# A change to a kernel

A Trainium2 kernel in Tile. Each change is traced through the code before it is run; then its result is given, and at the end why.

## The reference

~~~python
import math
import jax, jax.numpy as jnp
from jax import lax
import numpy as np
D_MODEL = 1024
BATCH = 1
SEQ = 1024
DEPTH = 2
N_MIXERS = 2
EXPAND = 2
BRANCH_WIDTH = EXPAND * D_MODEL
MEM_HEADS = 4
MEM_HEAD_DIM = 128
MEM_WIDTH = MEM_HEADS * MEM_HEAD_DIM
MIX_WIDTH = BRANCH_WIDTH - MEM_WIDTH
MEM_TOKENS = 256
DA_QK_DIM = 64
DA_V_DIM = 2 * DA_QK_DIM
DA_HEADS = MIX_WIDTH // DA_V_DIM
Q_BLOCK = 128
ROPE_THETA = 10000.0
POOL_WINDOWS = (2, 4, 8, 16)
N_POOL_GROUPS = len(POOL_WINDOWS)
POOL_GROUP_WIDTH = MIX_WIDTH // N_POOL_GROUPS
N_ATTN_LAYERS = (DEPTH + 1) // 2
N_POOL_LAYERS = DEPTH // 2
ATTN_IN_WIDTH = 3 * MIX_WIDTH + MEM_WIDTH + BRANCH_WIDTH
POOL_IN_WIDTH = MIX_WIDTH + MEM_WIDTH + BRANCH_WIDTH
POS_OFFSET_MAX = 1024
EPS = 1e-6
kernel_name = 'hybrid_diffattn_multiscale_pool_memcross'
def rms_norm(x, g):
    xf = x.astype(jnp.float32)
    y = xf * lax.rsqrt(jnp.mean(xf * xf, axis=-1, keepdims=True) + EPS)
    return (y * g.astype(jnp.float32)).astype(x.dtype)
def rope_tables(positions, dim):
    inv = ROPE_THETA ** (-jnp.arange(0, dim, 2, dtype=jnp.float32) / dim)
    ang = positions.astype(jnp.float32)[..., None] * inv
    ang = jnp.concatenate([ang, ang], axis=-1)
    return jnp.cos(ang), jnp.sin(ang)
def apply_rotary(x, cos, sin):
    x1, x2 = jnp.split(x, 2, axis=-1)
    rot = jnp.concatenate([-x2, x1], axis=-1)
    return (x.astype(jnp.float32) * cos + rot.astype(jnp.float32) * sin).astype(x.dtype)
def lambda_init_fn(layer_idx):
    return 0.8 - 0.6 * math.exp(-0.3 * layer_idx)
def diff_attention(u, positions, lam, subln_g, lambda_init):
    B, S, _ = u.shape
    q, k, v = jnp.split(u, 3, axis=-1)
    q = q.reshape(B, S, DA_HEADS, 2, DA_QK_DIM)
    k = k.reshape(B, S, DA_HEADS, 2, DA_QK_DIM)
    v = v.reshape(B, S, DA_HEADS, DA_V_DIM)
    cos, sin = rope_tables(positions, DA_QK_DIM)
    cos = cos[:, :, None, None, :]
    sin = sin[:, :, None, None, :]
    q = apply_rotary(q, cos, sin)
    k = apply_rotary(k, cos, sin)
    lf = lam.astype(jnp.float32)
    lam_full = jnp.exp(jnp.sum(lf[0] * lf[1])) - jnp.exp(jnp.sum(lf[2] * lf[3])) + lambda_init
    nb = S // Q_BLOCK
    qb = q.reshape(B, nb, Q_BLOCK, DA_HEADS, 2, DA_QK_DIM).transpose(1, 0, 2, 3, 4, 5)
    kpos = jnp.arange(S)
    scale = DA_QK_DIM ** -0.5
    def block(args):
        q_blk, start = args
        s = jnp.einsum('bqhmd,bkhmd->bhmqk', q_blk, k).astype(jnp.float32) * scale
        qpos = start + jnp.arange(Q_BLOCK)
        mask = kpos[None, :] <= qpos[:, None]
        s = jnp.where(mask, s, -jnp.inf)
        p = jax.nn.softmax(s, axis=-1)
        w = p[:, :, 0] - lam_full * p[:, :, 1]
        return jnp.einsum('bhqk,bkhe->bqhe', w.astype(v.dtype), v)
    starts = jnp.arange(nb) * Q_BLOCK
    o = lax.map(block, (qb, starts))
    o = o.transpose(1, 0, 2, 3, 4).reshape(B, S, DA_HEADS, DA_V_DIM)
    o = rms_norm(o, subln_g) * (1.0 - lambda_init)
    return o.reshape(B, S, MIX_WIDTH)
def multiscale_pool(u, w_group, scale):
    B, S, _ = u.shape
    uf = u.astype(jnp.float32)
    groups = jnp.split(uf, N_POOL_GROUPS, axis=-1)
    t_count = jnp.arange(1, S + 1)
    outs = []
    for ug, win in zip(groups, POOL_WINDOWS):
        c = jnp.cumsum(ug, axis=1)
        lag = jnp.concatenate([jnp.zeros((B, win, ug.shape[-1]), jnp.float32), c[:, :S - win]], axis=1)
        cnt = jnp.minimum(t_count, win).astype(jnp.float32)[None, :, None]
        outs.append((c - lag) / cnt - ug)
    pooled = jnp.stack(outs, axis=2).astype(u.dtype)
    mixed = jnp.einsum('bsgc,gcd->bsgd', pooled, w_group)
    return mixed.reshape(B, S, MIX_WIDTH) * scale
def memory_attention(q_mem, mem_n, w_kv):
    B, S, _ = q_mem.shape
    kv = jnp.einsum('bmd,de->bme', mem_n, w_kv)
    k, v = jnp.split(kv, 2, axis=-1)
    q = q_mem.reshape(B, S, MEM_HEADS, MEM_HEAD_DIM)
    k = k.reshape(B, MEM_TOKENS, MEM_HEADS, MEM_HEAD_DIM)
    v = v.reshape(B, MEM_TOKENS, MEM_HEADS, MEM_HEAD_DIM)
    s = jnp.einsum('bshd,bmhd->bhsm', q, k).astype(jnp.float32) * (MEM_HEAD_DIM ** -0.5)
    p = jax.nn.softmax(s, axis=-1).astype(v.dtype)
    o = jnp.einsum('bhsm,bmhd->bshd', p, v)
    return o.reshape(B, S, MEM_WIDTH)
def setup_inputs(seed: int = 0) -> dict:
    key = jax.random.key(seed)
    ks = jax.random.split(key, 16)
    f32 = jnp.float32
    x = jax.random.normal(ks[0], (BATCH, SEQ, D_MODEL), f32)
    mem = jax.random.normal(ks[1], (BATCH, MEM_TOKENS, D_MODEL), f32)
    offsets = jax.random.randint(ks[2], (BATCH, 1), 0, POS_OFFSET_MAX, dtype=jnp.int32)
    positions = (offsets + jnp.arange(SEQ, dtype=jnp.int32)[None, :]).astype(jnp.int32)
    ln_g = 1.0 + 0.02 * jax.random.normal(ks[3], (DEPTH, D_MODEL), f32)
    attn_w_in = jax.random.normal(ks[4], (N_ATTN_LAYERS, D_MODEL, ATTN_IN_WIDTH), f32) * D_MODEL ** -0.5
    attn_lambda = 0.1 * jax.random.normal(ks[5], (N_ATTN_LAYERS, 4, DA_QK_DIM), f32)
    attn_subln_g = 1.0 + 0.02 * jax.random.normal(ks[6], (N_ATTN_LAYERS, DA_V_DIM), f32)
    pool_w_in = jax.random.normal(ks[7], (N_POOL_LAYERS, D_MODEL, POOL_IN_WIDTH), f32) * D_MODEL ** -0.5
    pool_w_group = jax.random.normal(ks[8], (N_POOL_LAYERS, N_POOL_GROUPS, POOL_GROUP_WIDTH, POOL_GROUP_WIDTH), f32) * POOL_GROUP_WIDTH ** -0.5
    pool_scale = 1.0 + 0.02 * jax.random.normal(ks[9], (N_POOL_LAYERS, MIX_WIDTH), f32)
    mem_norm_g = 1.0 + 0.02 * jax.random.normal(ks[10], (D_MODEL,), f32)
    mem_w_kv = jax.random.normal(ks[11], (DEPTH, D_MODEL, 2 * MEM_WIDTH), f32) * D_MODEL ** -0.5
    w_out = jax.random.normal(ks[12], (DEPTH, BRANCH_WIDTH, D_MODEL), f32) * BRANCH_WIDTH ** -0.5
    final_g = 1.0 + 0.02 * jax.random.normal(ks[13], (D_MODEL,), f32)
    return {'x': x, 'mem': mem, 'positions': positions, 'ln_g': ln_g,
            'attn_w_in': attn_w_in, 'attn_lambda': attn_lambda, 'attn_subln_g': attn_subln_g,
            'pool_w_in': pool_w_in, 'pool_w_group': pool_w_group, 'pool_scale': pool_scale,
            'mem_norm_g': mem_norm_g, 'mem_w_kv': mem_w_kv, 'w_out': w_out, 'final_g': final_g}
def reference(x, mem, positions, ln_g, attn_w_in, attn_lambda, attn_subln_g,
              pool_w_in, pool_w_group, pool_scale, mem_norm_g, mem_w_kv, w_out, final_g):
    h = x
    mem_n = rms_norm(mem, mem_norm_g)
    for i in range(DEPTH):
        hn = rms_norm(h, ln_g[i])
        j = i // N_MIXERS
        if i % N_MIXERS == 0:
            proj = jnp.einsum('bsd,de->bse', hn, attn_w_in[j])
            u = proj[..., :3 * MIX_WIDTH]
            q_mem = proj[..., 3 * MIX_WIDTH:3 * MIX_WIDTH + MEM_WIDTH]
            gate = proj[..., 3 * MIX_WIDTH + MEM_WIDTH:]
            y = diff_attention(u, positions, attn_lambda[j], attn_subln_g[j], lambda_init_fn(i))
        else:
            proj = jnp.einsum('bsd,de->bse', hn, pool_w_in[j])
            u = proj[..., :MIX_WIDTH]
            q_mem = proj[..., MIX_WIDTH:MIX_WIDTH + MEM_WIDTH]
            gate = proj[..., MIX_WIDTH + MEM_WIDTH:]
            y = multiscale_pool(u, pool_w_group[j], pool_scale[j])
        m = memory_attention(q_mem, mem_n, mem_w_kv[i])
        z = jnp.concatenate([y, m], axis=-1) * jax.nn.silu(gate)
        h = h + jnp.einsum('bse,ed->bsd', z, w_out[i])
    return rms_norm(h, final_g)
_drawn_inputs = setup_inputs
def setup_inputs(seed=0):
    import zlib
    import numpy as np
    out = dict(_drawn_inputs(seed))
    spreads = {}
    factors = {'ln_g': 2.925,
     'attn_subln_g': 6.533,
     'pool_scale': 7.1,
     'mem_norm_g': 8.0,
     'final_g': 2.74}
    for name, (base, spread) in spreads.items():
        noise = np.random.default_rng([zlib.crc32(name.encode()), seed]).standard_normal(out[name].shape)
        drawn = base * np.exp(spread * noise) if base else spread * noise
        out[name] = __import__('jax').numpy.asarray(drawn.astype(out[name].dtype))
    for name, factor in factors.items():
        out[name] = (out[name] * factor).astype(out[name].dtype)
    return out
~~~

## The kernel

This version passes the check below. Parts that the changes do not touch are left out, as marked.

~~~python
import math
from contextlib import ExitStack
import numpy as np
import concourse.bacc as bacc
import concourse.bass as bass
import concourse.tile as tile
from concourse import mybir
from concourse.bass_utils import run_bass_kernel_spmd
F32 = mybir.dt.float32
F32R = mybir.dt.float32r
BF16 = mybir.dt.bfloat16
I32 = mybir.dt.int32
# ... lines 13 to 15 left out
DRAM = bass.MemoryType.DRAM
AX = mybir.AxisListType.X
P = 128
D = 1024
S = 1024
KT = D // P
HALF = 512
NH = 12
MH = 4
MEM = 256
EPS = 1e-6
# ... lines 27 to 42 left out
class Trunk:
    def __init__(self, tc, a):
        self.tc = tc
        self.nc = tc.nc
        self.a = a
    def build(self):
        tc = self.tc
        self.jobs = []
        self.owed = 0.0
        self.count = 0
# ... lines 53 to 58 stand in the diff
            self.const = ctx.enter_context(tc.tile_pool(name="const", bufs=1))
            self.wpool = ctx.enter_context(tc.tile_pool(name="weights", bufs=2))
            self.hpool = ctx.enter_context(tc.tile_pool(name="hidden", bufs=1))
            self.ps = ctx.enter_context(tc.tile_pool(name="psum", bufs=1, space=PSUM))
            self.dram = ctx.enter_context(tc.tile_pool(name="spill", bufs=1, space=DRAM))
            ctx.enter_context(tc.manual_schedule(engines={mybir.EngineType.PE}))
            self.setup()
            self.plan()
            self.stream = self.run_jobs()
            with tc.tile_pool(name="scale", bufs=1, reuse_waits="tile") as pool:
# ... lines 69 to 74 left out
    def tb(self, name):
        return self.ps.tile([P, HALF], F32, tag="t", bufs=2, name=name)
# ... lines 77 to 86 left out
    def load_split(self, wf, name, cols=D, dve=0, parts=1):
# ... lines 88 to 91 left out
        for lo in range(0, cols, n):
            nc.scalar.copy(wh[:, lo : lo + n], wf[:, lo : lo + n])
            for eng, c in ((nc.vector, slice(lo, lo + dve)), (nc.gpsimd, slice(lo + dve, lo + n))):
                if c.stop > c.start:
                    eng.tensor_tensor(wl[:, c], wf[:, c], wh[:, c].bitcast(F32), op=ALU.subtract)
        return wh, wl
    def mm3(self, out, sh, sl, mh, ml, first, last, more=False):
        nc = self.nc
        nc.tensor.matmul(out, sh, mh, start=first, stop=False, skip_group_check=more)
        nc.tensor.matmul(out, sh, ml, start=False, stop=False, skip_group_check=more)
        nc.tensor.matmul(out, sl, mh, start=False, stop=last, skip_group_check=more)
    def step(self, n):
        self.owed += n
        while self.owed >= 1:
            self.owed -= 1
            self.count += 1
            if next(self.stream, None) is None:
                self.owed = 0
                return
    def step_to(self, n):
        self.step(max(0, n - self.count - self.owed))
    def mark(self, name):
        def run(w):
            self.marks.add(name)
            yield True
        self.jobs.append((lambda: None, run))
        self.between(lambda: None)
    def between(self, fn):
        def run(w):
            fn()
            return iter(())
        self.jobs.append((lambda: None, run))
    def drain(self, name):
        while name not in self.marks:
            if next(self.stream, None) is None:
                break
            self.count += 1
        assert name in self.marks
        self.owed = 0.0
    def run_jobs(self):
        jobs = self.jobs
        w = jobs[0][0]()
        for i, (_, run) in enumerate(jobs):
# ... lines 135 to 137 left out
    def projection(self, src, name, evac, halves=(1, 0)):
# ... lines 139 to 141 left out
        self.jobs.append((lambda: self.load_w(src, name), run))
    def projection_pair(self, specs, first, second):
        held = []
        def load(src, name):
            w = self.load_w(src, name)
            held.append(w)
# ... lines 148 to 156 left out
        for (src, name, _), run in zip(specs, (run_first, run_second)):
            self.jobs.append((lambda src=src, name=name: load(src, name), run))
    def project(self, w, half, name, evac, bank=None):
        wh, wl = w
        out = (bank or self.pj)(f"{name}{half}")
        for k in range(KT):
            c = slice(k * P, (k + 1) * P)
# ... lines 164 to 170 left out
    def rsqrt_small(self, pool, ms, n, tag, rest=None):
        x = pool.tile([P, n], F32, tag=f"rsx{tag}", name=f"rsx{tag}")
        self.nc.vector.tensor_scalar(x, ms if rest is None else rest, EPS, None, op0=ALU.add)
        if rest is not None:
            self.nc.vector.tensor_tensor(x, x, ms, op=ALU.add)
        return self.newton(pool, x, n, tag)
    def newton(self, pool, x, n, tag):
        nc = self.nc
        yi = pool.tile([P, n], I32, tag=f"rsy{tag}", name=f"rsy{tag}")
        u = pool.tile([P, n], F32, tag=f"rsu{tag}", name=f"rsu{tag}")
        nc.vector.tensor_scalar(
            yi, x.bitcast(I32), -0.5, 1597463007.0, op0=ALU.mult, op1=ALU.add
        )
        y = yi.bitcast(F32)
        for _ in range(3):
            nc.vector.tensor_tensor(u, x, y, op=ALU.mult)
            nc.vector.scalar_tensor_tensor(u, u, -0.5, y, op0=ALU.mult, op1=ALU.mult)
            nc.vector.scalar_tensor_tensor(y, u, 1.5, y, op0=ALU.add, op1=ALU.mult)
        return y
    def mean_square(self, sqs, ones, n, name, bank=None):
        nc = self.nc
        out = (bank or self.tb)(name)
        for j in range(n):
            for i, sq in enumerate(sqs):
                nc.tensor.matmul(
                    out[:, j : j + 1], sq[:, j * P : (j + 1) * P], ones,
# ... lines 197 to 199 left out
    def diagonals(self, pool, r, n, tag, eng=None):
# ... lines 201 to 205 left out
        nc.vector.tensor_tensor(rl, r, rh.bitcast(F32), op=ALU.subtract)
        idb = self.ident.unsqueeze(1).to_broadcast([P, n, P])
        ds = []
        for part in (rh.bitcast(F32), rl):
            d = pool.tile([P, n, P], F32R, tag=f"bd{tag}", bufs=2, name=f"bd{tag}")
            eng.tensor_tensor(
                d, idb, part.unsqueeze(2).to_broadcast([P, n, P]), op=ALU.mult
            )
            ds.append(d)
        return ds
    def spread(self, ds, n, name):
        out = self.tb(name)[:, : n * P]
        for i, d in enumerate(ds):
            self.nc.tensor.matmul(
                out, self.ones_r, d.rearrange("p a b -> p (a b)"), start=(i == 0), stop=(i == 1)
# ... lines 221 to 224 left out
    def setup(self):
        nc, tc, a, const = self.nc, self.tc, self.a, self.const
        self.coef = const.tile([P, 2], F32, name="coef")
# ... lines 228 to 230 left out
        self.ident = cst[:, 0:P]
# ... lines 232 to 240 left out
        self.pscale = const.tile([P, NH], F32, name="pscale")
        nc.vector.tensor_scalar(self.pscale, g[:, 33:45], 0.5, None, op0=ALU.mult)
        self.ones_r = const.tile([P, P], F32R, name="ones_r")
        nc.scalar.activation(self.ones_r, self.ident, AF.Copy, scale=0.0, bias=1.0)
        self.inv_d = const.tile([P, 1], F32, name="inv_d")
        nc.vector.memset(self.inv_d, 1.0 / D)
        nc.scalar.activation(self.coef[:, 0:1], self.inv_d, AF.Sin)
        self.inv_v = const.tile([P, 1], F32, name="inv_v")
        nc.vector.memset(self.inv_v, 1.0 / P)
        self.z_dram = [
            [self.dram.tile([P, S], F32, name=f"z_{l}_{t}") for t in range(16)] for l in range(2)
        ]
        self.h_dram = [self.dram.tile([P, S], F32, name=f"h_{d}") for d in range(KT)]
        self.mq_dram = [
# ... lines 255 to 264 stand in the diff
            for l in range(2)
        ]
        self.mv_dram = [
            [self.dram.tile([P, HALF], F32, name=f"mv_{l}_{m}") for m in range(2)]
            for l in range(2)
        ]
    def prologue(self, pool):
        nc, a = self.nc, self.a
        xs = {}
        raw = []
        sums = [[], []]
        w = {}
        held = []
        def load_x(half, c):
            x = pool.tile([P, 2, HALF], F32, tag="eb", bufs=5, name=f"xf{half}{c}")
            nc.sync.dma_start(x, a["x"][half, :, 2 * c : 2 * c + 2, :])
            xs[half, 2 * c], xs[half, 2 * c + 1] = x[:, 0, :], x[:, 1, :]
        def hidden(half, ks):
            for d in ks:
# ... lines 284 to 290 stand in the diff
            def evac(half, out):
                fn = (self.query_evac, self.key_evac)[which]
                held.append((half, lambda: fn(0, self.qkv[0][which])(half, out)))
            for _ in self.project(w[which], half, f"{'qk'[which]}0", evac, bank):
                pass
        def spread(half):
            self.keep_spread(half)
            cols = slice(half * HALF, (half + 1) * HALF)
            c, s, r = (t[:, cols] for t in (self.cosr, self.sinr, self.rsb))
# ... lines 300 to 303 left out
            for h, fn in held:
                if h == half:
                    fn()
        load_x(1, 0)
        raw.append(self.load_dma(a["w_in0"][NH], "k0", parts=2))
        for c in range(1, 4):
            load_x(1, c)
        raw.append(self.load_dma(a["w_in0"][0], "q0"))
# ... lines 312 to 328 left out
        self.count = 4 * KT
    def memory_jobs(self, l):
# ... lines 331 to 335 left out
        def key(h):
            def run(w):
                wh, wl = w
                out = self.pj(f"mk{l}{h}")[:, :MEM]
                for k in range(KT):
                    c = slice(k * P, (k + 1) * P)
# ... lines 342 to 349 left out
            self.jobs.append((lambda: load(a["w_mk"][l, h], f"mk{l}{h}"), run))
        outs = []
        def value(kk):
            def run(w):
# ... lines 354 to 356 left out
                for m in range(2):
                    for k2 in range(2):
                        k = 2 * kk + k2
                        c = slice(k2 * HALF, (k2 + 1) * HALF)
                        t = slice(m * P, (m + 1) * P)
# ... lines 362 to 371 left out
            self.jobs.append((lambda: load(a["w_mv"][l, kk], f"mv{l}{kk}"), run))
        return key, value
    def load_memory(self):
        nc, a, sp = self.nc, self.a, self.kpool
        mf = sp.tile([P, KT, MEM], F32, name="mf")
# ... lines 377 to 380 left out
        for k in range(KT):
            h = sp.tile([P, MEM], F32R, name=f"mh{k}")
            l = sp.tile([P, MEM], F32R, name=f"ml{k}")
            gk = self.mem_g[:, k : k + 1]
            nc.scalar.activation(h, mf[:, k, :], AF.Copy, scale=gk)
            nc.vector.scalar_tensor_tensor(
                l, mf[:, k, :], gk, h.bitcast(F32), op0=ALU.mult, op1=ALU.subtract
            )
            self.mh.append(h)
            self.ml.append(l)
# ... lines 391 to 394 left out
        while n > 1:
            n //= 2
            nc.vector.tensor_tensor(mf[:, :n], mf[:, :n], mf[:, n : 2 * n], op=ALU.add)
        self.msq = mf[:, 0]
    def mem_means(self):
        ms = self.mean_square([self.msq], self.inv_d, 2, "ms_mem")
        with self.tc.high_priority(offset=SOON):
            self.rsm = self.rsqrt_small(self.kpool, ms, 2, "m")
            self.mem_diag = self.diagonals(self.kpool, self.rsm, 2, "m", self.nc.vector)
    def mem_spread(self):
        self.rsmb = self.kpool.tile([P, MEM], F32, name="rsmb")
        self.nc.scalar.copy(self.rsmb, self.spread(self.mem_diag, 2, "bcm"))
    def new_hidden(self, half, d, x, g):
# ... lines 408 to 412 left out
        nc.vector.scalar_tensor_tensor(l, x, gd, h.bitcast(F32), op0=ALU.mult, op1=ALU.subtract)
        self.hh[half][d] = h
        self.hl[half][d] = l
    def accumulate_square(self, pool, x, sums, d, name, tags, alone=False, by=None, add=None):
        nc = self.nc
        alone = alone and d == KT - 1
        tag, bufs = tags[0] if d == 0 else tags[1] if alone else tags[2]
        t = pool.tile([P, HALF], F32, tag=tag, bufs=bufs, name=f"ssq{name}")
        if by:
            by.tensor_tensor(t, x, x, op=ALU.mult)
        else:
            nc.scalar.activation(t, x, AF.Square)
        if d == 0 or alone:
            sums.append(t)
        else:
            (add or nc.gpsimd).tensor_tensor(sums[0], sums[0], t, op=ALU.add)
    def row_means(self, pool, sums, half, rest=None):
        ms = self.mean_square(sums, self.inv_d, 4, f"ms_h{half}", self.tb if rest is None else self.pj)
        with self.tc.high_priority(offset=SOON):
            self.row_rs = self.rsqrt_small(pool, ms, 4, "h", rest)
    def row_spread(self, half):
        bc = self.tb(f"bc_h{half}")
        for j in range(4):
            self.nc.tensor.matmul(
                bc[:, j * P : (j + 1) * P], self.row_rs[:, j : j + 1].to_broadcast([P, P]),
                self.ident, start=True, stop=True,
            )
        return bc
    def keep_spread(self, half, out=None):
        out = self.rsb[:, half * HALF : (half + 1) * HALF] if out is None else out
        self.nc.scalar.copy(out, self.row_spread(half))
        return out
    def rope_tables(self, sp):
        nc, a, cst = self.nc, self.a, self.cst
        n4 = S // 4
        pi = sp.tile([P, n4], I32, tag="wtl", bufs=2, name="pos_i")
        nc.gpsimd.dma_start(pi, a["positions"])
        ang, n = (
            sp.tile([P, n4], F32, tag="wth", bufs=2, name=f"angle{i}") for i in range(2)
        )
        trig = sp.tile([P, 2, n4], F32, tag="wtl", bufs=2, name="trig")
# ... lines 454 to 456 left out
        nc.vector.tensor_scalar(n, ang, INV2PI, MAGIC, op0=ALU.mult, op1=ALU.add)
        nc.vector.tensor_scalar(n, n, -MAGIC, None, op0=ALU.add)
        for part, x, out in ((C1, ang, ang), (C2, ang, ang), (C3, ang, s)):
            nc.vector.scalar_tensor_tensor(out, n, -part, x, op0=ALU.mult, op1=ALU.add)
        nc.vector.tensor_scalar(n, s, 0.5 * math.pi, -2.0 * math.pi, op0=ALU.is_gt, op1=ALU.mult)
        nc.vector.scalar_tensor_tensor(c, s, 0.5 * math.pi, n, op0=ALU.add, op1=ALU.add)
        nc.vector.tensor_scalar(trig, trig, 3.1415925, -3.1415925, op0=ALU.min, op1=ALU.max)
        nc.scalar.activation(trig, trig, AF.Sin)
        nc.sync.dma_start(self.trig_dram.rearrange("b f w t -> (b f) w t"), trig)
        for c in range(4):
            for w in range(2):
                nc.sync.dma_start(
                    self.trig[32 * c : 32 * c + 32, w, :].rearrange("p (b t) -> p b t", b=4),
                    self.trig_dram[:, :, w, :].rearrange("b f t -> f b t"),
# ... lines 471 to 481 stand in the diff
        sums = self.const.tile([P, 2], F32, name="lam_sums")
        nc.vector.reduce_sum(sums, prod, axis=AX)
        nc.scalar.activation(sums, sums, AF.Exp)
        nc.vector.memset(self.coef[:, 0:1], 1.0)
        nc.vector.tensor_tensor(self.coef[:, 1:2], sums[:, 1:2], sums[:, 0:1], op=ALU.subtract)
        nc.vector.tensor_scalar(
            self.coef[:, 1:2], self.coef[:, 1:2], -LAMBDA_INIT, None, op0=ALU.add
        )
    def gate_evac(self, get, box, name):
        nc = self.nc
        def evac(half, out):
            pool, bufs, tmp, nt = get()
            cols = slice(half * HALF, (half + 1) * HALF)
# ... lines 495 to 498 left out
            nc.vector.scalar_tensor_tensor(t, th, 1.0, t, op0=ALU.add, op1=ALU.mult)
            box[half] = t
        return evac
    def store_z(self, layer, t, half, z, eng=None):
        (eng or self.nc.sync).dma_start(
            self.z_dram[layer][t][:, half * HALF : (half + 1) * HALF], z
        )
    def mem_query_evac(self, get, layer, m):
        nc = self.nc
        def evac(half, out):
            pool, tag, bufs = get()
            cols = slice(half * HALF, (half + 1) * HALF)
# ... lines 511 to 514 left out
    def mem_query(self, pool, layer, m, half, bufs):
        nc = self.nc
        cols = slice(half * HALF, (half + 1) * HALF)
# ... lines 518 to 520 left out
        nc.scalar.copy(t[:, 0, :], f)
        nc.vector.tensor_tensor(t[:, 1, :], f, t[:, 0, :].bitcast(F32), op=ALU.subtract)
        return t
    def mem_kv(self, pool, layer, h):
# ... lines 525 to 533 left out
        nc.scalar.copy(t[:, 0, :], f)
        nc.vector.tensor_tensor(t[:, 1, :], f, t[:, 0, :].bitcast(F32), op=ALU.subtract)
        return t
    def mem_scores(self, pool, nm, q, kv, bufs):
        nc = self.nc
        st = pool.tile([P, 3, 4], F32, tag="mst", bufs=2, name=f"mst{nm}")
        sc = []
        for b in range(2):
            t = self.sb(f"ms{nm}{b}").rearrange("p (a m) -> p a m", a=2)
            for i in range(2):
                c = slice((2 * b + i) * P, (2 * b + i + 1) * P)
# ... lines 545 to 547 left out
                sc.append(t[:, i, :])
            nc.vector.reduce_max(st[:, 0, 2 * b : 2 * b + 2], t, axis=AX)
        nc.vector.tensor_scalar(st[:, 0, :], st[:, 0, :], -MSCALE, None, op0=ALU.mult)
        e = pool.tile([P, 4, MEM], F32, tag="me", bufs=bufs, name=f"me{nm}")
        for i in range(4):
            nc.scalar.activation(
                e[:, i, :], sc[i], AF.Exp, bias=st[:, 0, i : i + 1], scale=MSCALE,
                accum_out=st[:, 1, i : i + 1],
            )
        nc.vector.reciprocal(st[:, 2, :], st[:, 1, :])
        for i in range(4):
            nc.vector.tensor_scalar(
                e[:, i, :], e[:, i, :], st[:, 2, i : i + 1], 0.5, op0=ALU.mult, op1=ALU.mult
            )
        return e
    def mem_transpose(self, pool, nm, e, j):
        nc = self.nc
        t = self.tb(f"mt{nm}{j}")
        for i in range(4):
            nc.tensor.transpose(
                t[:, i * P : (i + 1) * P], e[:, i, j * P : (j + 1) * P], self.ident
# ... lines 569 to 571 left out
        nc.scalar.copy(wh, t)
        nc.vector.tensor_tensor(wl, t, wh.bitcast(F32), op=ALU.subtract)
        return wh, wl
    def mem_value(self, o, kv, j, w):
        nc = self.nc
        wh, wl = w
        c = slice(MEM + j * P, MEM + (j + 1) * P)
# ... lines 579 to 581 left out
    def mem_units(self, pool, layer, gates, starts, bufs=2):
# ... lines 583 to 594 left out
        def unit(m, half, at):
            nm = f"{layer}{m}{half}"
            def turn(j):
                live[nm, j] = self.mem_transpose(pool, nm, live[nm], j)
            def apply(j):
# ... lines 600 to 603 left out
                if j == 1:
                    z = pool.tile([P, HALF], F32, tag="z", bufs=2, name=f"mz{nm}")
                    nc.vector.tensor_tensor(z, o, gates[m][half], op=ALU.mult)
                    self.store_z(layer, NH + m, half, z)
            def first():
                live[nm] = scores(m, half)
            if half and m < 2:
                events.append((at - 18, lambda: load(m)))
            events.append((at - 9, first))
            for lag, fn, j in ((0, turn, 0), (1, turn, 1), (4, apply, 0), (6, apply, 1)):
                events.append((at + lag, lambda fn=fn, j=j: fn(j)))
        for (m, half), at in zip(units, starts):
            unit(m, half, at)
        base = self.count
        return [(base + at, fn) for at, fn in sorted(events, key=lambda x: x[0])]
    def play(self, events, until=None):
        while events and (until is None or events[0][0] < until):
            at, fn = events.pop(0)
            self.step_to(at)
            fn()
    def rotary(self, pool, half, out, name, scale=1.0):
        nc = self.nc
        cols = slice(half * HALF, (half + 1) * HALF)
# ... lines 627 to 635 left out
        nc.vector.tensor_tensor(f, f, rot, op=ALU.add)
        return f
    def query_evac(self, h, box):
        nc = self.nc
        def evac(half, out):
# ... lines 641 to 644 left out
            lo, hi = slice(0, 64), slice(64, 128)
            for m, own, other in ((0, lo, hi), (1, hi, lo)):
                nc.scalar.copy(t[own, m, :], f[own, :])
                nc.scalar.copy(t[other, m, :], f[own, :])
                nc.vector.tensor_tensor(
                    z[own, m, :], f[own, :], t[own, m, :].bitcast(F32), op=ALU.subtract
# ... lines 651 to 653 left out
    def key_evac(self, h, box):
        nc = self.nc
        def evac(half, out):
# ... lines 657 to 659 left out
            lo, hi = slice(0, 64), slice(64, 128)
            for m, own, other in ((0, lo, hi), (1, hi, lo)):
                nc.scalar.copy(t[own, m, :], f[own, :])
                nc.vector.tensor_tensor(
                    t[other, m, :], f[own, :], t[own, m, :].bitcast(F32), op=ALU.subtract
# ... lines 665 to 667 left out
    def value_evac(self, h, box):
        nc = self.nc
        def evac(half, out):
            pool = self.apool
            cols = slice(half * HALF, (half + 1) * HALF)
            f = pool.tile([P, HALF], F32, tag="rot", bufs=2, name=f"vf{h}{half}")
            nc.vector.tensor_tensor(f, out, self.rsb[:, cols], op=ALU.mult)
            def turn():
                t = self.tb(f"vt{h}{half}")
                for j in range(4):
                    c = slice(j * P, (j + 1) * P)
                    nc.tensor.transpose(t[:, c], f[:, c], self.ident)
                vh = pool.tile([P, HALF], F32R, tag="vh", bufs=3, name=f"vh{h}{half}")
                vl = pool.tile([P, HALF], F32R, tag="vl", bufs=3, name=f"vl{h}{half}")
                nc.scalar.copy(vh, t)
                nc.vector.tensor_tensor(vl, t, vh.bitcast(F32), op=ALU.subtract)
                box[half] = (vh, vl)
            self.turns.append((self.count + 4, turn))
        return evac
    def scores(self, pool, h, i, q, k, st):
        nc = self.nc
        n = (i + 1) * P
        half, off = divmod(i * P, HALF)
        qs = slice(off, off + P)
        size, tag = (S, "eb") if n > HALF else (HALF, "es")
        es = [
# ... lines 694 to 696 left out
        for kh in range(2 if n > HALF else 1):
            lo, hi = kh * HALF, min(n, (kh + 1) * HALF)
            w = slice(0, max(hi - lo, 256))
            sc = [self.sb(f"s{h}{i}{m}{kh}") for m in range(2)]
            for m in range(2):
                for part in range(2):
                    nc.tensor.matmul(
                        sc[m][:, w], q[half][part][:, m, qs], k[kh][:, m, w],
                        start=(part == 0), stop=(part == 1),
                    )
            for m in range(2):
                nc.vector.tensor_tensor_reduce(
                    out=es[m][:, lo:hi], in0=sc[m][:, : hi - lo],
                    in1=self.mask[:, S - n + lo : S - n + hi],
                    scale=1.0, scalar=least[m], op0=ALU.add, op1=ALU.min,
                    accum_out=st[:, kh, m : m + 1],
                )
                least[m] = st[:, kh, m : m + 1]
            self.step(2)
        for m in range(2):
            nc.scalar.activation(
                es[m][:, :n], es[m][:, :n], AF.Exp, bias=least[m], scale=-1.0,
                accum_out=st[:, 2, m : m + 1],
            )
        return es
    def combine(self, i, es, st):
# ... lines 723 to 731 stand in the diff
        )
    def turn_weights(self, pool, h, p, jj, w):
        nc = self.nc
        nm = f"{h}{p}{jj}"
        t = self.tb(f"wt{nm}")
        wh = pool.tile([P, HALF], F32R, tag="wth", bufs=2, name=f"wth{nm}")
        wl = pool.tile([P, HALF], F32R, tag="wtl", bufs=2, name=f"wtl{nm}")
        spans = [(0, HALF)]
# ... lines 740 to 743 left out
        for s in range(2):
            j = 2 * jj + s
            for b in range(2):
# ... lines 747 to 749 left out
                nc.tensor.transpose(t[:, c : c + P], w[b][:, j * P : (j + 1) * P], self.ident)
        with self.tc.high_priority(offset=SOON):
            for lo, hi in spans:
                nc.scalar.copy(wh[:, lo:hi], t[:, lo:hi])
                nc.vector.tensor_tensor(
                    wl[:, lo:hi], t[:, lo:hi], wh[:, lo:hi].bitcast(F32), op=ALU.subtract
                )
        return wh, wl
    def apply_weights(self, p, jj, w, v, o):
# ... lines 759 to 762 left out
        for s in range(2):
            j = 2 * jj + s
            vh, vl = v[j // 4]
            c = slice((j % 4) * P, (j % 4 + 1) * P)
            m = slice(s * 256, s * 256 + 256)
            ops.append((vh[:, c], vl[:, c], wh[:, m], wl[:, m]))
        seq = [(a, c) for a, b, c, d in ops] + [(b, c) for a, b, c, d in ops]
        seq += [(a, d) for a, b, c, d in ops]
        for n, (x, y) in enumerate(seq):
            nc.tensor.matmul(
                out, x, y, start=(jj == 0 and n == 0), stop=(jj == p and n == len(seq) - 1)
            )
# ... lines 775 to 806 stand in the diff
            if kind and kind[0][0] <= self.count:
                kind.pop(0)[1]()
                self.step(1)
    def plan(self):
        a = self.a
        w0, w1 = a["w_in0"], a["w_in1"]
        self.qkv = [({}, {}, {}) for _ in range(NH)]
        self.gates = [[{} for _ in range(16)] for _ in range(2)]
        def qkv(h, which):
            fn = (self.query_evac, self.key_evac, self.value_evac)[which]
            name = f"{'qkv'[which]}{h}"
            self.projection(w0[which * NH + h], name, fn(h, self.qkv[h][which]))
        def gate0(t):
            get = (lambda: (self.apool, 1, "rot", 2)) if t < NH else mget
            self.projection(
                w0[3 * NH + MH + t], f"ga{t}", self.gate_evac(get, self.gates[0][t], f"a{t}")
            )
        def mq0(m):
            get = lambda: (self.apool, "qk", 2) if m < 3 else (self.mpool, "ld", 2)
            self.projection(w0[3 * NH + m], f"mq{m}", self.mem_query_evac(get, 0, m))
        def mget():
            return self.mpool, 2, "tanh", 1
        qkv(0, 2)
        for h in range(1, NH):
# ... lines 831 to 836 left out
        gate0(NH - 1)
        mq0(2)
        self.mark("attn")
        keys, values = zip(*(self.memory_jobs(l) for l in range(2)))
        gate0(NH)
        mq0(3)
        gate0(NH + 1)
# ... lines 844 to 849 left out
        gate0(NH + 2)
# ... lines 851 to 853 left out
        gate0(NH + 3)
# ... lines 855 to 861 left out
    def plan_mixing(self, means0, spread0):
# ... lines 863 to 866 left out
        def mq1(m):
            return w1[NH + m], f"pmq{m}", self.mem_query_keep(m)
        def gate1(t):
            return w1[NH + MH + t], f"pga{t}", self.gate_keep(t)
        def u1(t):
            return w1[t], f"u{t}", self.pooled_keep(t)
        firsts = [self.pair(mq1(m), gate1(NH + m), m < 2) for m in range(MH)]
# ... lines 874 to 877 left out
        for i, p in enumerate(firsts):
# ... lines 879 to 911 left out
    def entry(self, prep, run, fetch=lambda: None):
        n = len(self.entries)
        self.entries.append((prep, fetch))
        boxes = {}
        def load():
            while self.ready < min(n + 4, len(self.entries)):
# ... lines 918 to 930 left out
            return self.box.pop(n)
        self.jobs.append((load, run))
    def split_box(self, box, f, n, by):
        self.nc.scalar.copy(box[:, 0, :n], f)
        by.tensor_tensor(box[:, 1, :n], f, box[:, 0, :n].bitcast(F32), op=ALU.subtract)
# ... lines 936 to 943 left out
    def product(self, p, n, bank=None):
        nc = self.nc
        (src0, name0, evac0), (src1, name1, evac1) = p["specs"]
        nm = f"{name0}_{name1}"
# ... lines 948 to 955 left out
        def prep(box):
# ... lines 957 to 968 left out
            by = nc.vector if n in (6, 3, 5) or p["vector"] or early else nc.gpsimd
# ... lines 970 to 1033 left out
    def slot(self, j, name, dtype=F32R):
        if j < 32:
            half, d, part = 1 - j // 16, j % 16 // 2, "hl"[j % 2]
# ... lines 1037 to 1042 left out
        by.tensor_tensor(l, f, h.bitcast(F32), op=ALU.subtract)
# ... lines 1044 to 1053 left out
        return range(KT) if half else [d for i in range(4) for d in (i, 4 + i)]
# ... lines 1055 to 1060 left out
    def blocks_second(self, bc):
# ... lines 1062 to 1072 left out
        def sub(out, a, b):
            return lambda i: v.tensor_tensor(out(i), a(i), b(i), op=ALU.subtract)
# ... lines 1075 to 1113 left out
    def attention_layer(self):
# ... lines 1115 to 1117 left out
        with tc.tile_pool(name="attn", bufs=1, reuse_waits="tile") as pool:
# ... lines 1119 to 1134 left out
            def score_block(h, i):
                q, k, _ = self.qkv[h]
                st = pool.tile([P, 4, 2], F32, tag="st", bufs=4, name=f"st{h}{i}")
                es = self.scores(pool, h, i, q, k, st)
                self.combine(i, es, st)
                ready[h, i] = es[0]
            self.step_to(44)
            score_block(0, 6)
            self.step(3)
# ... lines 1144 to 1147 left out
            self.run_hooks()
            self.step_to(58)
            self.run_hooks()
            self.step_to(60)
            groups = [(h, p, jj) for h in range(NH) for p, jj in order]
            turned = {}
            def turn(k):
                if k < len(groups):
                    h, p, jj = groups[k]
                    pair = [ready[h, 2 * p], ready[h, 2 * p + 1]]
                    turned[k] = self.turn_weights(pool, h, p, jj, pair)
            turn(0)
            o = None
            for k, (h, p, jj) in enumerate(groups):
                g = k % len(order)
                per_step = (64.0 if h + 1 < NH else 40.0) / len(order)
                if o is None:
                    o = self.ps.tile([P, HALF], F32, tag="o", name=f"o{h}{p}")
                turn(k + 1)
                todo = [x for x in ahead.get(g, ()) if h + x[0] < NH]
                self.step(1)
                for dh, i in todo:
                    score_block(h + dh, i)
                self.run_hooks()
                self.step(1)
                self.apply_weights(p, jj, turned.pop(k), self.qkv[h][2], o)
                if jj == p and p in (2, 0):
                    self.step(1)
                    half = p // 2
# ... lines 1177 to 1189 stand in the diff
        box = {}
        def evac(half, bank, more):
            if "u" not in box:
                box["u"] = self.upool.tile([P, PAD + S], F32, tag="u", bufs=2, name=f"u{t}")
                nc.gpsimd.memset(box["u"][:, :PAD], 0.0)
            u = box["u"]
            self.land(u[:, PAD + half * HALF : PAD + (half + 1) * HALF], bank, more)
            box[half] = True
# ... lines 1198 to 1201 left out
            else:
                self.late.append(lambda: pooled(u))
        def pooled(u):
            pool = self.xpool
            s, sh, base = u, 1, 0
            while sh < win:
                nxt = pool.tile([P, PAD + S], F32, tag="ws", bufs=2, name=f"ws{t}_{sh}")
                base += sh
                n = PAD + S - base
                (nc.gpsimd if sh == 1 else nc.vector).tensor_tensor(
                    nxt[:, base:], s[:, base:], s[:, base - sh : base - sh + n], op=ALU.add
                )
                s, sh = nxt, sh * 2
            f = pool.tile([P, PAD + S], F32, tag="ws", bufs=2, name=f"pool{t}")[:, :S]
            nc.vector.scalar_tensor_tensor(
                f, s[:, PAD:], 1.0 / win, u[:, PAD:], op0=ALU.mult, op1=ALU.subtract
# ... lines 1218 to 1221 left out
            nc.vector.tensor_tensor(f[:, :b], e[:, :b], u[:, PAD : PAD + b], op=ALU.subtract)
            ph = pool.tile([P, S], F32R, tag="ph", bufs=2, name=f"ph{t}")
            pl = pool.tile([P, S], F32R, tag="pl", bufs=2, name=f"pl{t}")
            nc.scalar.copy(ph, f)
            nc.vector.tensor_tensor(pl, f, ph.bitcast(F32), op=ALU.subtract)
            self.pooled[t] = (ph, pl)
        return evac
    def group(self, gi, c):
# ... lines 1230 to 1237 left out
        def run(box):
            ph, pl = self.pooled[3 * gi + c]
            if first:
                kinds = (self.tb, self.tb, self.sb, self.sb, self.sb)
                banks = [kind(f"grp{gi}{i}") for i, kind in enumerate(kinds)]
                banks.append(self.ps.tile([P, HALF], F32, tag="o", name=f"grp{gi}5"))
                self.banks[gi] = banks
            for dt in range(3):
                for half in (1, 0):
                    out = self.banks[gi][2 * dt + half]
                    k = slice(dt * P, (dt + 1) * P)
                    cols = slice(half * HALF, (half + 1) * HALF)
# ... lines 1250 to 1252 left out
                    if c == 2:
                        t = 3 * gi + dt
                        z = self.xpool.tile([P, HALF], F32, tag="z", bufs=2, name=f"pz{t}{half}")
                        nc.vector.scalar_tensor_tensor(
                            z, out, self.pscale[:, t : t + 1], self.gates[1][t][half],
                            op0=ALU.mult, op1=ALU.mult,
                        )
                        self.store_z(1, t, half, z, nc.scalar if gi == 3 else nc.sync)
                    yield True
        self.entry(prep, run, fetch)
    def pool(self, name):
        return self.tc.tile_pool(name=name, bufs=1, reuse_waits="tile")
    def memory_layer(self):
# ... lines 1266 to 1272 stand in the diff
                self.load_memory()
                self.play(units, base + 128)
                self.drain("memory")
            self.play(units)
            self.drain("mem0")
    def other_layers(self):
        self.nraw = 0
        self.box = {}
        self.hid = {}
        self.late = []
        with self.pool("blocks") as self.h2pool, self.pool("boxes") as self.spool:
            with self.pool("ev") as self.epool:
                with self.pool("out0") as self.opool:
                    self.drain("out0")
                with self.pool("u") as self.upool:
                    with self.pool("mem1") as self.mpool:
                        units = self.mem_units(
                            self.mpool, 1, self.gates[1][NH:], [30, 47, 39, 70, 63, 92, 85, 106],
# ... lines 1291 to 1293 left out
                    with self.pool("mix") as self.xpool:
                        for fn in self.late:
                            fn()
# ... lines 1297 to 1300 left out
    def out_jobs(self, layer):
# ... lines 1302 to 1309 left out
        def banks_of(r, half):
# ... lines 1311 to 1313 left out
            if r == 1:
                return [self.sb(f"ob{nm}{i}") for i in range(3)] + [self.tb(f"ob{nm}3")]
            return [self.tb(f"oc{nm}0"), self.ps.tile([P, HALF], F32, tag="o", name=f"oc{nm}1")]
        def operand(half, r, t):
# ... lines 1318 to 1330 left out
            nc.scalar.copy(z[:, 0, :], zf)
            nc.vector.tensor_tensor(
                z[:, 1, :], zf, z[:, 0, :].bitcast(F32), op=ALU.subtract
            )
            return z
        def chunk(half, r, kk):
            cols = slice(half * HALF, (half + 1) * HALF)
# ... lines 1338 to 1343 left out
            def run(got):
# ... lines 1345 to 1350 left out
                for k2, i in pairs:
                    if layer == 1 and half == 0 and widx == 15 and (k2, i) == pairs[-1]:
                        hs["rest"] = self.mean_square(ssum[0], self.inv_d, 4, "ms_rest")
                    c = slice((k2 * nd + i) * P, (k2 * nd + i + 1) * P)
# ... lines 1355 to 1363 left out
            self.jobs.append((load, run))
        def finish(half, d, bank):
            pool = self.opool
            cols = slice(half * HALF, (half + 1) * HALF)
# ... lines 1368 to 1381 left out
            nc.vector.tensor_tensor(h, bank, r, op=ALU.add)
            last = half == 0 and d > 4
            self.accumulate_square(
                pool, h, ssum[half], d, nm, (("ssum", 1), ("ssum_", 1), ("sqt", 2)),
                alone=layer == 1 and half == 0,
                add=nc.vector if last else None,
# ... lines 1388 to 1396 left out
        def spread(half):
# ... lines 1398 to 1406 left out
            if half:
                bc = self.opool.tile([P, HALF], F32, tag="bc", name="bcf")
                eng, by = nc.gpsimd, self.keep_spread(half, bc)
            else:
                eng, by = nc.vector, self.row_spread(half)
# ... lines 1412 to 1415 left out
        for half in (1, 0):
# ... lines 1417 to 1426 left out
def kernel(**inputs):
    f = {k: np.asarray(v) for k, v in inputs.items()}
    def rows(v, n):
# ... lines 1430 to 1485 left out
~~~

## The check

Each version is built for the chip and then run in the instruction-level simulator with its race detector on. The run must end, and the outputs must be finite and agree with the reference within bounds. A version can fail by a data race, a semaphore race, a deadlock, NaN or inf, wrong values, a read of memory that it has not written, or a refusal by the build. The simulator fills memory that was never written with NaN and refuses most reads of bytes that still belong to an earlier tile. Tile gives a tile its slot at its first write; tiles of one tag take their slots in the order in which the code first writes them, while other ready work may be reordered; a deadlock over slots is found when the kernel is built.

## Change 1, to the kernel above

~~~diff
--- before.py
+++ after.py
@@ -53,6 +53,7 @@
         self.marks = set()
         self.hooks = []
         self.turns = []
+        self.posts = []
         self.hh = [[None] * KT, [None] * KT]
         self.hl = [[None] * KT, [None] * KT]
         with ExitStack() as ctx:
@@ -255,10 +256,7 @@
             [self.dram.tile([P, S], F32, name=f"mq_{l}_{h}") for h in range(MH)]
             for l in range(2)
         ]
-        self.rs_dram = [
-            [self.dram.tile([4, P], F32, name=f"rs_{h}_{half}") for half in range(2)]
-            for h in range(NH)
-        ]
+        self.rs_dram = [self.dram.tile([8, P], F32, name=f"rs_{h}") for h in range(NH)]
         self.trig_dram = self.dram.tile([4, 32, 2, S // 4], F32, name="trig_all")
         self.mk_dram = [
             [self.dram.tile([P, MEM], F32, name=f"mk_{l}_{h}") for h in range(MH)]
@@ -284,7 +282,7 @@
                 self.new_hidden(half, d, xs[half, d], self.ln_g[0])
                 self.accumulate_square(
                     pool, xs[half, d], sums[half], d, f"x{half}{d}",
-                    (("sq", 1), ("og", 2), ("es", 4)), alone=half == 1, by=None if half else (None, nc.vector)[d % 2],
+                    (("sq", 2), ("og", 3), ("es", 4)), alone=half == 1, by=None if half else (None, nc.vector)[d % 2],
                     add=nc.vector if d > 3 else None,
                 )
         def project(which, half, bank):
@@ -471,11 +469,11 @@
                 )
     def lambda_full(self, sp):
         nc, a = self.nc, self.a
-        lam = sp.tile([P, HALF], F32, tag="z", name="lam")[:, :256].rearrange(
+        lam = sp.tile([P, HALF], F32, tag="z", bufs=2, name="lam")[:, :256].rearrange(
             "p (a b) -> p a b", a=4
         )
         nc.gpsimd.dma_start(lam, a["attn_lambda"].rearrange("o (a b) -> o a b", a=4)[0].partition_broadcast(P))
-        prod = sp.tile([P, HALF], F32, tag="sq", name="lam_prod")[:, :128].rearrange(
+        prod = sp.tile([P, HALF], F32, tag="sq", bufs=2, name="lam_prod")[:, :128].rearrange(
             "p (a b) -> p a b", a=2
         )
         nc.vector.tensor_tensor(prod, lam[:, 0:4:2, :], lam[:, 1:4:2, :], op=ALU.mult)
@@ -723,9 +721,9 @@
         nc = self.nc
         n = (i + 1) * P
         nc.vector.reciprocal(st[:, 3, :], st[:, 2, :])
-        nc.vector.tensor_tensor(st[:, 3, :], st[:, 3, :], self.coef, op=ALU.mult)
         nc.gpsimd.tensor_scalar(
-            es[1][:, :n], es[1][:, :n], st[:, 3, 1:2], 1.0, op0=ALU.mult, op1=ALU.mult
+            es[1][:, :n], es[1][:, :n], st[:, 3, 1:2], self.coef[:, 1:2],
+            op0=ALU.mult, op1=ALU.mult,
         )
         nc.vector.scalar_tensor_tensor(
             es[0][:, :n], es[0][:, :n], st[:, 3, 0:1], es[1][:, :n], op0=ALU.mult, op1=ALU.add
@@ -775,32 +773,40 @@
     def attend_post(self, pool, h, half, o, g):
         nc = self.nc
         nm = f"{h}{half}"
-        sq = pool.tile([P, HALF], F32, tag="sq", name=f"sq{nm}")
-        sh = pool.tile([P, HALF], F32R, tag="sqh", name=f"sqh{nm}")
-        sl = pool.tile([P, HALF], F32R, tag="sql", name=f"sql{nm}")
-        og = pool.tile([P, HALF], F32, tag="og", bufs=2, name=f"og{nm}")
+        sq = pool.tile([P, HALF], F32, tag="sq", bufs=2, name=f"sq{nm}")
+        og = pool.tile([P, HALF], F32, tag="og", bufs=3, name=f"og{nm}")
         with self.tc.high_priority(offset=SOON):
             nc.scalar.activation(sq, o, AF.Square)
             nc.vector.scalar_tensor_tensor(og, o, self.subln, g, op0=ALU.mult, op1=ALU.mult)
-        nc.scalar.copy(sh, sq)
-        nc.gpsimd.tensor_tensor(sl, sq, sh.bitcast(F32), op=ALU.subtract)
+        self.posts.append((half, sq, og))
+        if half:
+            return
+        posts, self.posts = self.posts, []
         def norm():
-            t = self.tb(f"ms{nm}")
-            for i, part in enumerate((sh, sl)):
-                nc.tensor.matmul(t, self.ones_r, part, start=(i == 0), stop=(i == 1))
-            x = pool.tile([P, P], F32, tag="rsxa", name=f"rsx{nm}")
-            for j in range(4):
-                p = slice(32 * j, 32 * j + 32)
-                nc.vector.tensor_scalar(
-                    x[p, :], t[p, j * P : (j + 1) * P], 1.0 / P, EPS, op0=ALU.mult, op1=ALU.add
+            t = self.tb(f"ms{nm}")[:, :8]
+            for half, sq, _ in posts:
+                for j in range(4):
+                    c = 4 * half + j
+                    nc.tensor.matmul(
+                        t[:, c : c + 1], sq[:, j * P : (j + 1) * P], self.inv_v,
+                        start=True, stop=True,
+                    )
+            y = self.rsqrt_small(pool, t, 8, "a")
+            self.hooks.insert(0, (self.count + 1, lambda: turn(y)))
+        def turn(y):
+            t = self.tb(f"rt{nm}")[:8, :P]
+            nc.tensor.transpose(t, y, self.ident)
+            row = pool.tile([8, P], F32, tag="row", name=f"row{nm}")
+            nc.scalar.copy(row, t)
+            nc.sync.dma_start(self.rs_dram[h], row)
+            rows = self.rs_dram[h].rearrange("c t -> (c t)")
+            for half, _, og in posts:
+                z = pool.tile([P, HALF], F32, tag="z", bufs=2, name=f"z{h}{half}")
+                nc.sync.dma_start(
+                    z, rows[half * HALF : (half + 1) * HALF].partition_broadcast(P)
                 )
-            y = self.newton(pool, x, P, "a")
-            row = self.rs_dram[h][half]
-            nc.sync.dma_start(row, y.rearrange("(j r) t -> j r t", j=4)[:, 0, :])
-            z = pool.tile([P, HALF], F32, tag="z", name=f"z{nm}")
-            nc.sync.dma_start(z, row.rearrange("j t -> (j t)").partition_broadcast(P))
-            nc.gpsimd.tensor_tensor(z, z, og, op=ALU.mult)
-            self.store_z(0, h, half, z)
+                nc.gpsimd.tensor_tensor(z, z, og, op=ALU.mult)
+                self.store_z(0, h, half, z)
         self.hooks.append((self.count + DUE, norm))
     def run_hooks(self):
         for kind in (self.hooks, self.turns):
@@ -1177,13 +1183,12 @@
                     self.attend_post(pool, h, half, o, self.gates[0][h][half])
                     o = None
                 self.step_to(60 + 64 * h + per_step * (g + 1))
-            self.hooks = [(0, fn) for _, fn in self.hooks]
             self.step(2)
-            while len(self.hooks) > 1:
-                self.run_hooks()
-                self.step(2)
+            while self.hooks:
+                self.hooks.pop(0)[1]()
+                if "attn" not in self.marks:
+                    self.step(2)
             self.drain("attn")
-            self.run_hooks()
     def pooled_keep(self, t):
         nc = self.nc
         win = WINDOWS[t // 3]
@@ -1266,7 +1271,7 @@
         with self.pool("memx") as self.mpool:
             base = self.count
             units = self.mem_units(
-                self.mpool, 0, self.gates[0][NH:], [100, 105, 111, 116, 122, 127, 133, 138]
+                self.mpool, 0, self.gates[0][NH:], [100, 105, 111, 116, 122, 128, 134, 140]
             )
             units = [(base + 41, self.mem_means), (base + 47, self.mem_spread)] + units
             with self.pool("memory") as self.kpool:
~~~

### Trace

1. The diff, hunk by hunk.
 - `build`: adds `self.posts = []`.
 - `setup`: `rs_dram` becomes one DRAM tile `[8, P]` per head instead of two `[4, P]`.
 - `prologue`: tag `sq` goes from 1 to 2 bufs, and `og` from 2 to 3.
 - `lambda_full`: tags `z` and `sq` are asked for with `bufs=2`.
 - `combine`: the multiply of `st[:, 3, :]` by `coef` goes. The GpSimd `tensor_scalar` takes `self.coef[:, 1:2]` as its second scalar.
 - `attend_post`: `sqh` and `sql` go. Posts are paired per head. `norm` writes 8 PSUM columns, and `turn` transposes them to `row`, then DRAM, then two broadcast `z` tiles.
 - `attention_layer`: the tail loop runs every hook before `drain("attn")`.
 - `memory_layer`: the last three starts become 128, 134, 140.

2. `combine`. Before, `st[:,3,0]` was 1/sum0 times `coef[:,0:1]`, which `lambda_full` sets by `memset(self.coef[:, 0:1], 1.0)`, and `st[:,3,1]` was 1/sum1 times `coef[:,1:2]`. Now es[1] is multiplied by 1/sum1 and then by `coef[:,1:2]`, and es[0] by 1/sum0. The product is the same up to rounding. Both pointer scalars are F32 `[P,1]` in SBUF, so the shared-dtype rule the Trainium skill gives for the Vector engine would be met too. `coef` has the same writers, and the old vector op read it at this same place in the code. Tile orders the new GpSimd read behind the vector writes.

3. Order of the halves. The call is made when `jj == p and p in (2, 0)`, with `half = p // 2`. The contents of `order` are not printed. A pairing of 1 then 0 needs p=2 to close before p=0. If 0 came first, the first flush would hold only half 0 and a later one would mix heads. The prologue, the pair of projections and `for half in (1, 0)` all run half 1 first, but the line building `order` is left out. The author's `if half: return` assumes it.

4. `norm`, with real numbers. Half 1, j=0 gives c=4; half 1, j=3 gives c=7; half 0, j=0 gives c=0. Each matmul has stationary `sq[:, j*P:(j+1)*P]` (K=128, M=128) and moving `inv_v` `[128,1]`, both F32. The output is `t[m, c]` = sum over channels of sq/128, which is the mean over 128 value dims for token 128c+m. All eight columns are written. Could one `start=True` damage another column in the bank? By the Trainium skill's PSUM page, `first_mm` clears bits and not data, and no column is accumulated further, so finished columns stay. `inv_v` is filled in `setup` by `nc.vector.memset(self.inv_v, 1.0 / P)` and lives in the const pool.

5. `rsqrt_small(pool, t, 8, "a")`. `x` is `[P,8]`, equal to t plus EPS. `newton` uses `rsya` and `rsua` with the same width. One PSUM input goes to one vector op. The old path multiplied by 1/P and added EPS, so the value is the same. The old `[P,P]` tiles under these tags are gone from this function, so the width is consistent in the printed lines.

6. `turn`. The input `y` is `[128,8]`, the identity is `[128,128]` and the output is `[:8, :P]`: K=128, M=8, N=128, all F32, start partition 0. `row` is `[8,P]` and the copy fills it. Row c, column m is token 128c+m. Flattened, `rows[512:1024]` is half 1 and `rows[0:512]` is half 0, matching c = 4·half + j. The DRAM tile is written by `dma_start(self.rs_dram[h], row)` and then read twice. Being on the same queue would not order these, as the Trainium skill's DMA page warns. They are accesses to one tracked DRAM tile, so Tile supplies the completion wait.

7. Closures. `norm` loops with `for half, sq, _ in posts`, which makes `half` local to `norm`, and `turn` does the same. `posts` is the local list, rebound before `self.posts = []`. The lambda holds the `y` passed to it. `nm` is the half-0 name and is unique per head. `z{h}{half}` is unique too.

8. Slots over heads. `sq(h,1)` and `sq(h,0)` take both slots, and `sq(h+1,1)` needs `norm(h)`. For ten groups of 6.4 steps, half 0 of head 0 ends near count 120 and half 1 of head 1 is posted near 166, about 45 steps later. For the last head the step is 4.0, so the gap is about 29. Is `norm` issued inside it? It is due at `self.count + DUE`, and `DUE` stands in left-out lines. Were it above about 29, the square would wait on a later PE matmul while holding the single `o` bank, which is a cycle. No printed value says so.

9. `og` has 3 slots: `og(1,1)` takes the third, and `og(1,0)` needs the slot freed by the GpSimd multiply in `turn` of head 0. `turn` is inserted at the front with `count + 1`, so it runs at the next `run_hooks` after `norm`. `y` (one slot) is read by that transpose before the next head's newton. `row` is freed by its DMA. `z` has two slots, each freed by its store. None of these waits needs a later PE instruction.

10. PSUM tag `t`, two banks. `norm` takes one and the vector add frees it; `turn` takes one and the scalar copy frees it. The PE transpose waits for the newton chain, which waits only on earlier PE matmuls, so no cycle forms.

11. Tail loop. After the last group the count is 60+704+40 = 804, then 806. `self.hooks.pop(0)[1]()` runs `norm`, which inserts `turn`; the list is non-empty, 2 more steps follow, then `turn`. The loop then ends. `posts` is empty since the last call had half 0. Assuming 16 steps per projection, 51 projections end at 816, so the mark is not overrun, and the guard on `marks` limits further steps. `drain("attn")` follows.

12. Prologue and `lambda_full`. The larger counts agree at every printed use of `sq` (2, 2, 2), `og` (3, 3) and `z` in this pool (2, 2). More slots only loosen waits.

13. Space in the attention pool: minus `sqh` and `sql` 4096 bytes, minus three 512-byte newton tiles, plus `sq`, `og` and `z` 6144, plus `row` 512, plus three of 32 bytes. The net is +1120 bytes per partition. The total cannot be formed.

14. Memory starts. Unit 5 now has its first turn at base+128, so `play(units, base + 128)` leaves it until after `kpool` closes; the transposed weights come from `mpool`, still open. Gates are needed no earlier than before. The last event moves from 144 to 146. Could `step_to` pass the `mem0` mark and load an out job before `opool` exists? The job counts after `attn` are partly left out, so this stays open.

15. Weighing. The arithmetic, indices, layouts and operands all check. The places that rest on unseen lines include `order`, `DUE`, the distance to `mem0`, and the total of step 13. None shows a fault in print. The riskiest new access is the broadcast read of `rs_dram[h]`, closed by the tracked write `dma_start(self.rs_dram[h], row)` with c = 4·half + j matching the slice. The forecast is a pass, with a deadlock over `sq` or a build-time failure at the memory tail as the remaining risks.

Verdict before the run: it passes the check (chance of passing: 79 in 100).

### Result

The version passed the check. It also gave the right result on a Trainium2 chip.

## Why change 1 passed

A near version produced NaN or inf:

~~~text
NonfiniteError: z_0_11_98 has 65536 nan elements, 100%
~~~

From that version to this one:

~~~diff
--- before.py
+++ after.py
@@ -1184,11 +1184,10 @@
                     o = None
                 self.step_to(60 + 64 * h + per_step * (g + 1))
-            self.hooks = [(0, fn) for _, fn in self.hooks]
             self.step(2)
-            while len(self.hooks) > 1:
-                self.run_hooks()
-                self.step(2)
+            while self.hooks:
+                self.hooks.pop(0)[1]()
+                if "attn" not in self.marks:
+                    self.step(2)
             self.drain("attn")
-            self.run_hooks()
     def pooled_keep(self, t):
         nc = self.nc
@@ -1273,5 +1272,5 @@
             base = self.count
             units = self.mem_units(
-                self.mpool, 0, self.gates[0][NH:], [100, 105, 111, 116, 122, 127, 133, 138]
+                self.mpool, 0, self.gates[0][NH:], [100, 105, 111, 116, 122, 128, 134, 140]
             )
             units = [(base + 41, self.mem_means), (base + 47, self.mem_spread)] + units
~~~

The change splits the post work of each head into two hooks: `norm` runs first and then queues `turn` through `self.hooks.insert(0, ...)`. Only `turn` writes `rs_dram[h]`, forms `z` and calls `self.store_z(0, h, half, z)`. The place most easily broken is the tail for head 11, whose `norm` is queued in the last group.

The passing tail is `while self.hooks: self.hooks.pop(0)[1]()`. It pops `norm`, sees the inserted `turn`, and pops that too, whatever its due count.

The near version kept `while len(self.hooks) > 1` and one final `self.run_hooks()`. With only head 11's `norm` left, the loop does not turn. `run_hooks` tests each list with a single `if`, so it runs `norm`, which inserts `turn` at `self.count + 1`, then steps once and moves on to `self.turns`. `turn` is never called, so neither half of head 11 is stored. The other lines that differ, the memory starts, time units that store only tiles `NH + m`, which are 12 to 15, so they cannot leave tile 11 unwritten.

The message names `z_0_11_98`, layer 0, tile 11, with 65536 NaN elements. That is 128 × 512, one half-tile read, all of it unwritten. The rule comes from the code: a hook that queues a hook needs a drain that runs until the list is empty. The NaN fill is the checker's stated rule.

The trace in hindsight. The forecast was right. Step 11 decided it: it followed `norm`, the inserted `turn`, and the empty list. The last weighing ranked the `rs_dram` read as riskiest, although the near fault sat in the tail.

One number is off. Step 8: "the gap is about 29". With its own placing of the halves it is 6.4 + 6 × 4.0 = 30.4 steps.

Step 3 rested on the left-out `order`, steps 8 and 9 on `DUE`, step 14 on unprinted jobs, and step 13 on an unformed total. The pass settles for this build that the halves pair, the slots do not deadlock, the space fits, and `mem0` is met in time.

To carry over. When a deferred callback is split so that the first part queues a second, run the final drain by hand for the last item and check that it continues until the list is empty, not for a fixed number of calls.
